# A change to a kernel

A Trainium2 kernel in raw Bass. Each change is traced through the code before it is run; then its result is given, and at the end why.

## The inputs

From the reference program:

~~~python
D_MODEL = 1024
BATCH = 1
SEQ = 256
DEPTH = 2
N_A_LAYERS = DEPTH // 2
N_B_LAYERS = DEPTH - N_A_LAYERS
D_FF = 2816
CHUNK = 128
GMLP_HALF = 2 * D_MODEL
GMLP_GROUPS = 16
GMLP_GROUP_DIM = GMLP_HALF // GMLP_GROUPS
N_HEADS = 8
QK_NOPE = 128
QK_ROPE = 64
V_DIM = 128
KV_RANK = 256
Q_RANK = 512
Q_BLOCK = 128
ROPE_THETA = 10000.0
RMS_EPS = 1e-6
LN_EPS = 1e-5
NEG_INF = -1e30
DEPTH_2 = 1
RET_HEADS = 4
RET_DK = 64
RET_DV = 128
RET_QK = RET_HEADS * RET_DK
RET_V = RET_HEADS * RET_DV
FOX_HEADS = 8
FOX_DH = 64
FOX_W = FOX_HEADS * FOX_DH
D_FF_2 = -(-8 * D_MODEL // (3 * 256)) * 256
ROPE_BASE = 10000.0
EPS = 1e-6
IN_SIZES = (RET_QK, RET_QK, RET_V, RET_V, FOX_W, FOX_W, FOX_W, FOX_HEADS, D_MODEL, D_MODEL)
IN_COLS = sum(IN_SIZES)
_drawn_inputs = setup_inputs
def setup_inputs(seed=0):
    out = dict(first_inputs(seed))
    for name, value in second_inputs(seed + 1).items():
        if name != "x":
            out[name + "_2"] = value
    return out
def setup_inputs(seed=0):
    import zlib
    import numpy as np
    out = dict(_drawn_inputs(seed))
    spreads = {}
    factors = {'ffn_post_g': 3.545,
     'mix_pre_g': 2.775,
     'gmlp_ln_g': 6.568,
     'gmlp_ln_b': 6.641,
     'gmlp_b_s': 4.179,
     'kv_norm_g': 4.416,
     'kv_a_norm_g': 4.601,
     'mla_q_norm_g': 8.0,
     'g_mix_2': 6.411,
     'g_ret_norm_2': 8.0,
     'g_fox_q_2': 8.0,
     'g_fox_k_2': 8.0,
     'g_ffn_2': 7.154}
    for name, (base, spread) in spreads.items():
        noise = np.random.default_rng([zlib.crc32(name.encode()), seed]).standard_normal(out[name].shape)
        drawn = base * np.exp(spread * noise) if base else spread * noise
        out[name] = __import__('jax').numpy.asarray(drawn.astype(out[name].dtype))
    for name, factor in factors.items():
        out[name] = (out[name] * factor).astype(out[name].dtype)
    return out
~~~

## The kernel

This version passes the check below. Parts that the changes do not touch are left out, as marked.

~~~python
from contextlib import ExitStack
import math
import numpy as np
import concourse.bass as bass
from concourse import mybir
ALU = mybir.AluOpType
ACT = mybir.ActivationFunctionType
AX_X = mybir.AxisListType.X
F32 = mybir.dt.float32
F32R = mybir.dt.float32r
I32 = mybir.dt.int32
P = 128
BANK = 512
SLOTS = 6
UNIT = 1024
RMS_EPS = 1e-6
LN_EPS = 1e-5
ROPE_BASE = 10000.0
# ... lines 19 to 22 left out
def shape_constants(s, rope, heads_r):
# ... lines 24 to 37 left out
    freq = (1.0 / (ROPE_BASE ** (np.arange(half, dtype=f) / f(half))).astype(f)).astype(f)
    ang = (np.arange(s, dtype=f)[:, None] * freq[None, :]).astype(f).astype(np.float64)
# ... lines 40 to 47 left out
def gate_up_tiles(gate, up, width):
    def tiled(w):
        stages, d, f = w.shape
        return w.reshape(stages, d // (2 * P), 2, P, f // width, width).transpose(0, 4, 1, 3, 2, 5)
    both = np.stack([tiled(gate), tiled(up)], axis=5)
    return np.ascontiguousarray(both.reshape(both.shape[:4] + (4 * width,)))
def laid_out(arrays):
    out = dict(arrays)
# ... lines 56 to 63 stand in the diff
    S, D = a["x"].shape[1:]
    TT = S // P
    KC = D // P
    F = a["ffn_w_down"].shape[2]
    NF = a["ffn_tiles"].shape[1]
    FT = F // NF
    HALF = a["gmlp_ln_g"].shape[-1]
    GROUPS = a["gmlp_w_s"].shape[1]
    GD = HALF // GROUPS
    R_KV = a["w_ukv"].shape[0]
    R_Q = a["mla_w_uq"].shape[1]
    ROPE = a["w_dkv"].shape[1] - R_KV
# ... lines 76 to 88 left out
    with ctx:
        def sb(name, shape, dt=F32):
            return ctx.enter_context(nc.sbuf_tensor(name, shape, dt))
        sems = {}
        def sem(name):
            if name not in sems:
                sems[name] = ctx.enter_context(nc.semaphore(name))
            return sems[name]
        raw = sb("raw", [P, SLOTS, UNIT])
        whi = sb("whi", [P, SLOTS, UNIT], F32R)
        wlo = sb("wlo", [P, SLOTS, UNIT], F32R)
# ... lines 100 to 109 left out
        gcol = sb("gcol", [P, P])
# ... lines 111 to 116 left out
        ps = ctx.enter_context(nc.psum_tensor("ps", [P, 8, BANK], F32))
        def view(at, *dims):
            n = math.prod(dims)
            v = arena[:, at:at + n]
            names = "abcd"[:len(dims)]
            if len(dims) == 1:
                return v
# ... lines 124 to 134 stand in the diff
        krope2 = view(640, TT, 2, ROPE)
        krt2 = view(12800, 2, S)
        knt = view(1152, H, S)
        v_mla = view(3200, TT, H * P)
        qlat = view(5248, TT, R_Q)
        qnt = view(6272, H, S)
        qrope = view(8320, TT, H, ROPE)
        qrt = view(9344, H // 2, S)
        rope_t = view(10368, 2, H * RH)
# ... lines 144 to 191 left out
        def root(name, scale, eps, n=1, signals=1, halves=1):
# ... lines 193 to 195 left out
        def pre(k, t):
# ... lines 197 to 226 left out
        raw_in = [sem(f"raw_in{i}") for i in range(SLOTS)]
# ... lines 228 to 251 left out
        def _(sp):
            use = [0] * SLOTS
            def take(s):
                use[s] += 1
                return use[s] - 1
            def load(s, n, dst, src):
                if not (isinstance(n, int) and n == 0):
                    sp.wait_ge(lo_done[s], n)
                sp.dma_start(dst, src).then_inc(raw_in[s], 16)
            def pair(s):
                return raw[:, s, :].rearrange("p (c n) -> p c n", c=2)
            def gate_up(s, n, tiles, j):
                load(s, n, raw[:, s, :], tiles[bass.ds(j, 1), s, :, :].rearrange("a p n -> p (a n)"))
            def rows(s, n, w, c):
                wc = w[:, bass.ds(c, 1), :].rearrange("p c n -> p (c n)")
                load(s, n, raw[:, s, :], wc)
            def chunked(w):
                return w.rearrange("(c p) n -> p c n", p=P)
            def ffn_first(tiles, slots=range(4)):
                for s in slots:
                    gate_up(s, take(s), tiles, 0)
            ffns = [0]
# ... lines 274 to 280 stand in the diff
                    for s in range(4):
                        gate_up(s, take(s), tiles, 1)
                ahead, behind = [n - 1 for n in use[:4]], [n - 1 for n in use[4:]]
                parts = len(between) + 1
                for part in range(parts):
                    with sp.Fori(1 + part * (NF - 2) // parts, 1 + (part + 1) * (NF - 2) // parts) as j:
                        for s in range(4):
                            gate_up(s, j + ahead[s], tiles, j + 1)
                        for f in range(2):
                            rows(4 + f, j + behind[f], down, j * 2 + f)
                    if part < len(between):
                        between[part]()
                for s in range(SLOTS):
                    use[s] += NF - 2
                xraw = extra(ffns[0])
                ffns[0] += 1
                for f in range(2):
                    sp.dma_start(xraw[:, f, :], down[:, 2 * NF - 2 + f, :]).then_inc(sem(f"end_in{f}"), 16)
                if following:
                    following()
# ... lines 301 to 305 left out
            def wide(w, col0, tiles):
                base = list(use)
                with sp.Fori(0, tiles) as i:
                    for s in range(4):
                        tile512(s, i + base[s], w, i * BANK + col0)
                for s in range(4):
                    use[s] += tiles
            def one_tile(w, col):
                return lambda: [tile512(s, take(s), w, col) for s in range(4)]
            def all_rows(slots, w):
                for c, s in enumerate(slots):
# ... lines 317 to 336 stand in the diff
            def load_post(g):
                k = posts[0]
                if k >= 2:
                    sp.wait_ge(sem("h_new"), 4 * (k - 1))
# ... lines 341 to 349 stand in the diff
                sp.dma_start(sin2[:], a["c_sin"].rearrange("(t p) d -> p t d", p=P)).then_inc(sem("rope2_in"), 16)
                sp.dma_start(bfor[:], a["b_forget_2"][0].partition_broadcast(P)).then_inc(sem("bfor_in"), 16)
            def load_ln(dst, src, half):
                cut = slice(half * HALF // 2, (half + 1) * HALF // 2)
                sp.dma_start(dst[:, cut], src[0, cut].partition_broadcast(P)).then_inc(sem("ln_in"), 16)
            w_in = chunked(a["gmlp_w_in"][0])
            ffn_rest(a["ffn_tiles"][0], a["ffn_w_down"][0, 0],
# ... lines 357 to 372 left out
            ffn(a["ffn_tiles"][1], a["ffn_w_down"][0, 1],
                (lambda: load_post(a["ffn_post_g"][0, 1]), lambda: load_post(a["ffn_post_g"][1, 0])), all_dkv)
            ukv = chunked(a["w_ukv"])
            def ukv_unit(i):
                s = UKV[i]
                w = ukv[:, i % 2, (i // 2) * UNIT:(i // 2 + 1) * UNIT]
                load(s, take(s), raw[:, s, :], w)
            ukv_unit(0)
            ukv_unit(1)
# ... lines 382 to 388 stand in the diff
                load(s, take(s), raw[:, s, 0:768], w)
            all_rows(WO, chunked(a["mla_w_o"][0]))
            w_in2 = chunked(a["w_in_2"][0])
            ffn(a["ffn_tiles"][3], a["ffn_w_down"][1, 1],
                (lambda: load_post(a["ffn_post_g"][1, 1]),), one_tile(w_in2, MIX2[0]))
            s = 4
            load(s, take(s), raw[:, s, 0:8 * KC].rearrange("p (c n) -> p c n", c=KC), w_in2[:, :, Z_F:Z_F + 8])
            def mix2_tiles(first, last):
                for n in range(first, last):
                    one_tile(w_in2, MIX2[n])()
            mix2_tiles(1, 3)
            sp.wait_ge(sem("h_new"), 24)
            sp.dma_start(upto, a["c_upto"]).then_inc(sem("cum_c_in"), 16)
            sp.dma_start(ones, a["c_ones"]).then_inc(sem("cum_c_in"), 16)
# ... lines 403 to 408 left out
            sp.dma_start(decay, a["c_decay"].rearrange("p (h n) -> p h n", h=HR)).then_inc(sem("decay_in"), 16)
            sp.dma_start(gret, a["g_ret_norm_2"][0].partition_broadcast(P)).then_inc(sem("gret_in"), 16)
            def selectors(pad, base):
                for e in range(2):
                    at_ = base[e]
                    sp.dma_start(pad[at_:at_ + 32, e::2, :], a["c_sel"][:, e::2, :]).then_inc(sem("sel_in"), 16)
            selectors(qpad, (64, 0))
            mix2_tiles(4, 7)
            sp.wait_ge(*sums("foxk", 1))
# ... lines 418 to 428 left out
            ffn(a["ffn_tiles"][4], a["w_down_2"][0])
            for n, (t, at, width) in enumerate(ENDS):
                sp.wait_ge(sem("h_new"), 29 + n)
                cut = slice(at, at + width)
                sp.dma_start(out[0, t * P:(t + 1) * P, cut], h[:, t, cut]).then_inc(sem("out_done"), 16)
            sp.wait_ge(sem("out_done"), 16 * len(ENDS))
        @block.gpsimd
        def _(pool):
# ... lines 437 to 443 left out
            step(nc.gpsimd.affine_select(out=ident[:], in_=ident[:], compare_op=ALU.is_ge, fill=0.0, base=0,
                                         pattern=[[-1, P]], channel_multiplier=1))
            nc.gpsimd.affine_select(out=ident[:], in_=ident[:], compare_op=ALU.is_ge, fill=0.0, base=0,
                                    pattern=[[1, P]], channel_multiplier=-1).then_inc(sem("ident_made"), 1)
# ... lines 448 to 455 stand in the diff
                if halves == 2:
                    step(nc.gpsimd.tensor_scalar(total, total, st("s_" + name)[:, 1:2], eps, ALU.add, ALU.add))
                else:
                    step(nc.gpsimd.tensor_scalar(total, total, scale, eps, ALU.mult, ALU.add))
# ... lines 460 to 462 left out
        def _(act):
            use = [0] * SLOTS
            seen = {}
            own = [0]
            def count(name, by=1):
# ... lines 468 to 474 stand in the diff
                    for c in range(2):
                        cut, k = slice(c * BANK, c * BANK + (width or BANK)), gain_col[gain] + 2 * s + c
                        ins = nc.scalar.activation(whi[:, s, cut], raw[:, s, cut], ACT.Copy, scale=gcol[:, k:k + 1])
                elif each is not None:
                    ins = nc.scalar.activation(whi[:, s, 0:width], raw[:, s, 0:width], ACT.Copy, scale=gcol[:, each:each + 1])
                else:
                    ins = nc.scalar.copy(whi[:, s, 0:width or UNIT], raw[:, s, 0:width or UNIT])
                ins.then_inc(hi_done[s], 1)
            def take(s):
                use[s] += 1
                return use[s] - 1
            def highs(slots, gain=None, width=None):
                for s in slots:
                    high(s, take(s), gain, width)
            def following(gain=None, width=None):
                return lambda s: high(s, take(s), gain, width)
# ... lines 491 to 495 left out
            def ffn_first(name, pre):
                more = following(name)
                act.wait_ge(*rooted(pre + "0"))
                tile0()
                gated_tile(0, pre)
                for s in range(3):
                    more(s)
                act.wait_ge(*rooted(pre + "1"))
# ... lines 504 to 510 stand in the diff
                def first_hidden(j=0):
                    act.wait_ge(sem("hid_full"), b + j + 1)
                    nc.scalar.copy(hthi[:].rearrange("p c n -> p (c n)"), ps[:, 6, :]).then_inc(sem("ht_high"), 1)
                def place_blocks(j):
                    act.wait_ge(sem("hid_blocks"), j + (turned + 1 - early))
                    for i in range(2):
                        for k in range(4):
                            out = hid_turned[32 * k:32 * k + 32, :].rearrange("p (ct i x) -> p i ct x", ct=4, i=4)[:, i]
                            ins = nc.scalar.copy(out, hid_blocks[32 * i:32 * i + 32, k * P:(k + 1) * P].rearrange(
                                "p (ct x) -> p ct x", ct=4))
                    ins.then_inc(sem("hid_turned"), 1)
                def turned_hidden(j):
                    act.wait_ge(sem("hid_direct"), j + (turned + 1 - early))
                    act.wait_ge(sem("hid_turned"), j + (turned + 1 - early))
                    nc.scalar.copy(hthi[:].rearrange("p c n -> p (c n)"), hid_turned).then_inc(sem("ht_high"), 1)
                def turned_tile(t):
# ... lines 527 to 531 left out
                    for f in range(2 * t):
                        act.wait_ge(*latest(4 + f))
                        nc.scalar.copy(hthi[:, f, cut], ps[:, 6 + f, 0:P]).then_inc(sem("ht_high"), 1)
                def tile(j, last=turned_hidden):
                    for s in range(3):
                        high(s, j + base[s], name)
                    act.wait_ge(slot_used[3], j + base[3])
# ... lines 539 to 541 left out
                    if last is turned_hidden:
                        place_blocks(j)
                        act.wait_ge(slot_used[5], j + base[5])
                        turned_hidden(j)
                    for s in (4, 5):
                        high(s, j + base[s])
                    if last is first_hidden:
                        first_hidden(j)
                if early:
                    first_hidden()
# ... lines 552 to 557 stand in the diff
                with act.Fori(2 if amid else 1, NF - 1) as j:
                    tile(j)
                for s in range(SLOTS):
                    use[s] += NF - 2
                n = count("ffns")
                xraw = extra(n - 1)
                for f in range(2):
                    act.wait_ge(sem(f"end_in{f}"), 16 * n)
                    nc.scalar.copy(xhi[:, f, :], xraw[:, f, :]).then_inc(sem("x_high"), 1)
# ... lines 567 to 584 left out
            def squares(src, name, t, part):
                if sum_before[name]:
                    act.wait_ge(sem("sum_ready"), sum_before[name])
                nc.scalar.activation(sq_out[:, 0:src.shape[-1]] if part is None
                                     else sq_out[:, part * BANK:(part + 1) * BANK], src, ACT.Square,
                                     scale=square_scale.get(name, 1.0), accum_out=st("s_" + name)[:, part or 0:(part or 0) + 1]).then_inc(sem("sum_ready"), 1)
# ... lines 591 to 640 left out
            def wide(pairs, gain, root, func, dst, then, opening, between=None):
                base = list(use)
                def tile(i, par, more, first=False):
                    def evacuate(t):
                        return nc.scalar.activation(dst(t, i * 1024 + par * BANK), ps[:, 4 + 2 * par + t, :], func,
                                                    scale=st(f"r_{root}{t}"))
                    if first:
                        act.wait_ge(*rooted(root + "0"))
                        tile0()
                        evacuate(0)
                    for s in range(3):
                        more(s)
                    if first:
                        act.wait_ge(*rooted(root + "1"))
                    act.wait_ge(slot_used[3], i * 2 + (base[3] + par))
                    for t in range(1 if first else 0, TT):
                        ins = evacuate(t)
                    ins.then_inc(sem("wide_read"), 1)
                    more(3)
                def more(i, par):
                    return lambda s: high(s, i * 2 + (base[s] + par), gain)
                tile(0, 0, more(0, 0), opening)
                tile(0, 1, more(0, 1))
                if between:
                    between()
                if pairs > 2:
                    with act.Fori(1, pairs - 1) as i:
                        for par in range(2):
                            tile(i, par, more(i, par))
                tile(pairs - 1, 0, more(pairs - 1, 0))
                for s in range(4):
                    use[s] += 2 * pairs - 1
                tile(pairs - 1, 1, then)
            act.dma_start(gcol[:, 0:row], a["gain_cols"]).then_inc(sem("gcol_in"), 16)
            act.wait_ge(sem("pool_own"), 1)
            nc.scalar.activation(st("table"), half_neg[:, 0:1], ACT.Silu)
# ... lines 677 to 691 stand in the diff
                act.wait_ge(sem(f"x_in{t}"), 16)
# ... lines 693 to 702 stand in the diff
            act.wait_ge(*rooted("pre_ffn001"))
# ... lines 704 to 723 stand in the diff
                               ).then_inc(sem("flip_high"), 1)
                if r < 2:
                    highs([4 + r])
                if r >= 2 and r < 7:
                    highs(W_OUT[2 * r + 2:2 * r + 4])
            done = latest(W_OUT[-1])
            after_rows("post_mix0", "pre_ffn01", done, following("ffn01"))
            ffn_first("ffn01", "pre_ffn01")
            highs([4, 5])
            rest = ffn_rest("ffn01", "pre_ffn01", following("kv", R_KV + ROPE))
# ... lines 734 to 737 left out
            def ckv_out(t):
                act.wait_ge(*rooted(f"pre_kv{t}"))
                nc.scalar.activation(ckv[:, t, :], ps[:, t, 0:R_KV + ROPE], ACT.Copy,
                                     scale=st(f"r_pre_kv{t}")).then_inc(sem("ckv_ready"), 1)
# ... lines 742 to 753 left out
            nc.scalar.copy(kthi[:, 8:10, :].rearrange("p c n -> p (c n)"), ps[:, 6, :]).then_inc(sem("flip_high"), 1)
            act.wait_ge(sem("krt_full"), 1)
            for e in range(2):
                own = slice(64 * e, 64 * e + 64)
                nc.scalar.copy(krt2[own, e, :], ps[own, 7, 0:S]).then_inc(sem("krt_ready"), 1)
# ... lines 759 to 775 left out
            rest = ffn_rest("ffn10", "pre_kv", following("mix1"))
# ... lines 777 to 779 left out
            def q_out(t):
                act.wait_ge(*rooted(f"pre_mix1{t}"))
                nc.scalar.activation(qlat[:, t, :], ps[:, 4 + t, :], ACT.Copy,
                                     scale=st(f"r_pre_mix1{t}")).then_inc(sem("qlat_ready"), 1)
# ... lines 784 to 819 left out
            def exponentials(kind, scale_of, probs, turned_probs, sums_of, after=None):
                for i in range(H + 1):
                    if i < H:
                        act.wait_ge(sem(kind + "_max_ready"), i + 1)
                        for t in range(TT):
                            blk = probs[:, i % 3, 0:P] if t == 0 else probs[:, i % 3, P:3 * P]
                            ins = nc.scalar.activation(blk, blk, ACT.Exp, bias=st(f"{kind}_nmax{i}", TT)[:, t:t + 1],
                                                       scale=scale_of(t), accum_out=sums_of(i, t))
# ... lines 828 to 857 left out
            rest = ffn_rest("ffn11", "pre_ffn11", following("mix2"))
# ... lines 859 to 866 left out
            def mix2_out(n, t, func=ACT.Copy):
                return nc.scalar.activation(z[:, t, MIX2[n]:MIX2[n] + BANK], ps[:, MIX2_BANK[n] + t, :], func,
                                            scale=st(f"r_pre_mix2{t}"))
# ... lines 870 to 884 left out
            for n in range(1, 4):
                for s in range(2):
                    more(s)
                if n == 3:
                    act.wait_ge(sem("f_turned"), 1)
                    for t in range(TT):
                        ins = nc.scalar.activation(st("f16", 32)[:, 16 * t:16 * t + 16], ps[:, 1, 16 * t:16 * t + 16], ACT.Copy,
                                                   scale=st(f"r_pre_mix2{t}"))
                    ins.then_inc(sem("f_ready"), 1)
                more(2)
                if n == 3:
                    act.wait_ge(sem("logf_x"), 1)
                    nc.scalar.activation(logf[:, 1, :], logf[:, 1, :], ACT.Exp, scale=-1.0).then_inc(sem("logf_e"), 1)
# ... lines 898 to 900 left out
                if n == 2:
                    act.wait_ge(*f_done)
                    nc.scalar.copy(f_t, ps[0:16, 0, 0:S]).then_inc(sem("f_read"), 1)
# ... lines 904 to 945 left out
            def fox_probs(i):
                act.wait_ge(sem("fox_pt_full"), i + 1)
                nc.scalar.copy(pt2_sb[:, i % 2, :], ps[:, 6, 0:3 * P]).then_inc(sem("fox_pt_ready"), 1)
# ... lines 949 to 1008 left out
        def _(dve):
# ... lines 1010 to 1015 left out
            def mark(ins):
                own[0] += 1
                ins.then_inc(sem("dve_own"), 1)
            def settle():
                dve.wait_ge(sem("dve_own"), own[0])
            def f32(x):
                return x.bitcast(F32)
            def low(s, n, gain=None, width=None, each=None):
                dve.wait_ge(hi_done[s], n + 1)
                if gain is not None:
                    for c in range(2):
                        cut, k = slice(c * BANK, c * BANK + (width or BANK)), gain_col[gain] + 2 * s + c
                        ins = nc.vector.scalar_tensor_tensor(out=wlo[:, s, cut], in0=raw[:, s, cut], scalar=gcol[:, k:k + 1],
                                                             in1=f32(whi[:, s, cut]), op0=ALU.mult, op1=ALU.subtract)
                elif each is not None:
                    ins = nc.vector.scalar_tensor_tensor(out=wlo[:, s, 0:width], in0=raw[:, s, 0:width],
                                                         scalar=gcol[:, each:each + 1], in1=f32(whi[:, s, 0:width]),
                                                         op0=ALU.mult, op1=ALU.subtract)
                else:
                    w = slice(0, width or UNIT)
                    ins = nc.vector.tensor_tensor(wlo[:, s, w], raw[:, s, w], f32(whi[:, s, w]), ALU.subtract)
                ins.then_inc(lo_done[s], 1)
            def take(s):
                use[s] += 1
                return use[s] - 1
            def lows(slots, gain=None, width=None):
                for s in slots:
                    low(s, take(s), gain, width)
            def following(gain=None, width=None):
                return lambda s: low(s, take(s), gain, width)
# ... lines 1046 to 1063 left out
            def ffn_first(name, pre):
                more = following(name)
                count("tile0_done")
                gated_tile(0, pre, count("silu_done"))
                for s in range(3):
                    more(s)
                gated_tile(1, pre, count("silu_done"))
                more(3)
# ... lines 1072 to 1078 stand in the diff
                    nc.vector.tensor_tensor(htlo[:].rearrange("p c n -> p (c n)"), ps[:, 6, :],
                                            f32(hthi[:]).rearrange("p c n -> p (c n)"), ALU.subtract
                                            ).then_inc(sem("ht_low"), 1)
# ... lines 1082 to 1096 left out
                def tile(j, turned=turned_hidden):
# ... lines 1098 to 1104 left out
                    if turned is turned_hidden:
                        hid_direct()
                        turned_hidden(j)
                    for s in (4, 5):
                        low(s, j + base[s])
                    if turned is first_hidden:
                        first_hidden(j)
                if first_turns[name]:
# ... lines 1113 to 1118 stand in the diff
                with dve.Fori(2 if amid else 1, NF - 1) as j:
                    tile(j)
                for s in range(SLOTS):
# ... lines 1122 to 1152 left out
            def renew(name, t, halves=(0, 1)):
                dve.wait_ge(*rooted(f"{name}{t}"))
                settle()
                for half in halves:
                    cut = slice(half * BANK, (half + 1) * BANK)
                    nc.vector.scalar_tensor_tensor(out=h[:, t, cut], in0=fg[:, t, cut], scalar=st(f"r_{name}{t}"),
                                                   in1=h[:, t, cut], op0=ALU.mult, op1=ALU.add).then_inc(sem("h_new"), 1)
# ... lines 1160 to 1216 left out
            def wide(pairs, gain, then):
                base = list(use)
                with dve.Fori(0, pairs - 1) as i:
                    for par in range(2):
                        for s in range(4):
                            low(s, i * 2 + (base[s] + par), gain)
                for s in range(4):
                    use[s] += 2 * pairs - 2
                for s in range(4):
                    low(s, take(s), gain)
                for s in range(4):
                    then(s)
# ... lines 1229 to 1249 left out
            k = gain_col["ffn00"]
            for s in range(4):
                for c, done in enumerate((sem("chunk_low"), lo_done[s])):
                    dve.wait_ge(sem("xt_high"), 2 * s + c + 1)
                    nc.vector.tensor_tensor(ktlo[:, 2 * s + c, :], xt[:, 2 * s + c, :], f32(kthi[:, 2 * s + c, :]), ALU.subtract
                                            ).then_inc(sem("xt_low"), 1)
                    if c:
                        dve.wait_ge(hi_done[s], take(s) + 1)
# ... lines 1258 to 1264 stand in the diff
            count("tile0_done")
            for s in range(3):
                more(s)
# ... lines 1268 to 1280 stand in the diff
                mark(nc.vector.tensor_scalar(whole, whole, ROUND, -ROUND, ALU.add, ALU.add))
                settle()
                src = ang
                for part in TWO_PI:
                    for t in range(TT):
                        mark(nc.vector.scalar_tensor_tensor(out=dst[:, t, :], in0=whole[:, t, :], scalar=-part,
                                                            in1=src[:, t, :], op0=ALU.mult, op1=ALU.add))
                    settle()
                    src = dst
# ... lines 1290 to 1297 stand in the diff
            V_TILES = HALF // BANK
            for k in range(2 * V_TILES):
                if k + 1 < 2 * V_TILES:
                    lows([0, 1, 2, 3], "mix0")
                else:
                    lows([0, 1, 2])
# ... lines 1304 to 1315 left out
                if V_TILES - 1 <= k < V_TILES - 1 + 2 * TT:
                    t, second = divmod(k - V_TILES + 1, 2)
# ... lines 1318 to 1320 left out
                    else:
                        dve.wait_ge(*rooted("ln"))
                        settle()
                        nc.vector.scalar_tensor_tensor(out=v_sb[:, t, :], in0=v_sb[:, t, :], scalar=st("r_ln")[:, t:t + 1],
                                                       in1=ln_b, op0=ALU.mult, op1=ALU.add).then_inc(sem("v_ready"), 1)
# ... lines 1326 to 1350 left out
            rest = ffn_rest("ffn01", "pre_ffn01", following("kv", R_KV + ROPE))
# ... lines 1352 to 1361 left out
            for t in range(TT):
                ins = nc.vector.tensor_tensor_reduce(out=fg[:, t, 0:R_KV], in0=ckv[:, t, 0:R_KV], in1=ckv[:, t, 0:R_KV],
                                                     scale=1.0, scalar=0.0, op0=ALU.mult, op1=ALU.add,
# ... lines 1365 to 1367 left out
            dve.wait_ge(sem("rope_ready"), 1)
# ... lines 1369 to 1395 left out
            rest = ffn_rest("ffn10", "pre_kv", following("mix1"))
# ... lines 1397 to 1426 left out
            def softmax(kind, probs, after, first):
# ... lines 1428 to 1434 left out
                def normed(i):
# ... lines 1436 to 1440 left out
                    nc.vector.tensor_scalar(probs[:, i % 3, P:3 * P], probs[:, i % 3, P:3 * P], rcp[:, 1:2], None,
                                            ALU.mult).then_inc(sem(kind + "_p_ready"), 1)
# ... lines 1443 to 1475 left out
            rest = ffn_rest("ffn11", "pre_ffn11", following("mix2"))
            after_ffn("post_ffn11", 5, rest)
            dve.wait_ge(raw_in[4], 16 * use[4] + 16)
# ... lines 1479 to 1513 left out
            nc.vector.scalar_tensor_tensor(out=logf[:, 1, :], in0=logf[:, 0, :], scalar=-1.0, in1=logf[:, 0, :],
                                           op0=ALU.mult, op1=ALU.max).then_inc(sem("logf_x"), 1)
# ... lines 1516 to 1556 left out
            def spread(e):
                nk, nq = (slice(64, 96), slice(96, 128)) if e == 0 else (slice(0, 32), slice(32, 64))
                nc.vector.tensor_scalar(kpad[nk, e::2, :], cumt[nk, :].unsqueeze(1).to_broadcast([32, 4, S]),
                                        -1.0, None, ALU.mult).then_inc(sem("bias_ready"), 1)
# ... lines 1561 to 1584 left out
            for t in range(TT):
                rt = ro_t[:, t, :].rearrange("p (h n) -> p h n", h=HR)
                nc.vector.tensor_tensor(rt, rt, st("r_ret")[:, HR * t:HR * (t + 1)].unsqueeze(2).to_broadcast([P, HR, P]),
                                        ALU.mult).then_inc(sem("ro_ready"), 1)
# ... lines 1589 to 1595 left out
            def fox_out(half):
# ... lines 1597 to 1602 left out
                for t in range(TT):
                    rcp = st("fox_rcp", TT * H)[:, t * H + half * 4:t * H + half * 4 + 4]
                    nc.vector.tensor_tensor(
                        z[:, t, Z_QF + half * S:Z_QF + (half + 1) * S].rearrange("p (h d) -> p h d", h=4),
                        ps[:, 7, t * S:(t + 1) * S].rearrange("p (h d) -> p h d", h=4),
                        rcp.unsqueeze(2).to_broadcast([P, 4, 64]), ALU.mult).then_inc(sem("fo_ready"), 1)
# ... lines 1609 to 1677 left out
        def _(pe):
# ... lines 1679 to 1696 left out
            def take(s):
                use[s] += 1
                return use[s] - 1
            def turn(bank, src, chunks=4):
                for c in range(chunks):
                    ins = nc.tensor.transpose(ps[:, bank, c * P:(c + 1) * P], src(c), ident[:])
                return ins
            def flip(t, src, banks=(6, 7), ready=None):
                for b, bank in enumerate(banks):
                    if ready:
                        ready(b)
                    turn(bank, lambda c: src(4 * b + c, t)).then_inc(sem("flip_full"), 1)
# ... lines 1709 to 1726 left out
            def opening(k, n_of, width=BANK, bank=4, between=None):
                base = seen["kt_ready"] - 2
                for t in range(TT):
                    for s in range(4):
                        made(s, n_of(s))
                        if s % 2 == 0:
                            pe.wait_ge(sem("kt_ready"), base + 2 * t + s // 2 + 1)
# ... lines 1734 to 1758 left out
            def end_rows(slots, chunks, k, turned=0):
                tail = range(chunks - 4, chunks)
                for t in range(TT):
# ... lines 1762 to 1767 left out
                    for half in range(2):
                        for c in tail[2:]:
                            if t == 0 and half == 0:
                                made(slots[c], take(slots[c]))
                                if turned:
                                    pe.wait_ge(sem("kt_ready"), turned)
# ... lines 1774 to 1786 left out
            def first_tile():
                for s in range(4):
                    n = take(s)
                    for c in range(2):
                        k = 2 * s + c
                        high, low = slot(s, lambda x: x[:, c * BANK:(c + 1) * BANK])
# ... lines 1793 to 1815 left out
            def ffn_rest(following=None, flip_free=None, down_free=None, amid=None, early=0, apart=False):
                b, b_ht = seen.get("hid_ready", 0), seen.get("ht_low", 0)
                base = [n - 1 for n in use[:4]] + [n + (1 if amid else 0) for n in use[4:]]
# ... lines 1819 to 1832 left out
                def gate_up(j, t):
                    for s in range(4):
                        made(s, j + base[s])
                        for c in range(2):
                            k = 2 * s + c
                            ins = product(ps[:, 4 + t, :], kt(k, t), slot(s, lambda x: x[:, c * BANK:(c + 1) * BANK]),
                                          k == 0, k == KC - 1)
                        if t:
                            ins.then_inc(slot_used[s], 1)
                    return ins
# ... lines 1843 to 1878 left out
                gate_up(last, 0).then_inc(sem("tile0_done"), 1)
# ... lines 1880 to 1905 left out
            def wide(pairs, k=None, between=None):
                base, b = list(use), seen.get("wide_read", 0)
                def tile(i, par, first=False):
                    pe.wait_ge(sem("wide_read"), i * 2 + (b + par + 1))
                    if first:
                        opening(k, lambda s: base[s])
                    else:
                        tile_product(lambda s: i * 2 + (base[s] + par), bank=4 + 2 * par)
                tile(0, 0, k is not None)
                tile(0, 1)
                if between:
                    between()
                with pe.Fori(1, pairs) as i:
                    for par in range(2):
                        tile(i, par)
                for s in range(4):
                    use[s] += 2 * pairs
                count("wide_read", 2 * pairs)
            def warm(n):
# ... lines 1925 to 1942 stand in the diff
                                           v_sb[:, :, g * GD:(g + 1) * GD], start=True, stop=True)
                ins.then_inc(sem("spatial_full"), 1)
            def gmlp_out(r):
# ... lines 1946 to 1970 left out
            pe.wait_ge(sem("kt_ready"), kt_base + GROUPS // 2 - 1)
# ... lines 1972 to 2016 left out
            ffn_rest(flip_free=(sem("knt_ready"), 4), down_free=(sem("v_read"), 2), following=4, amid=lambda: keys_values(1), early=first_turns["ffn10"])
# ... lines 2018 to 2070 left out
            def attention(kind, scores, output, probs, probs_ready, turned_probs, filler):
                def turn_probs(i):
# ... lines 2073 to 2075 left out
                    turn(6, lambda b: probs[:, i % 3, b * P:(b + 1) * P], 3).then_inc(sem(kind + "_pt_full"), 1)
# ... lines 2077 to 2341 left out
~~~

## The check

Each version is built for the chip and then run in the instruction-level simulator with its race detector on. The run must end, and the outputs must be finite and agree with the reference within bounds. A version can fail by a data race, a semaphore race, a deadlock, NaN or inf, wrong values, a read of memory that it has not written, or a refusal by the build. The simulator fills memory that was never written with NaN and refuses most reads of bytes that still belong to an earlier tile. The race detector takes semaphore waits and drains, with what follows from them, as order. Queue order serves between TensorE's matmuls and transposes, except in the row-tile case below; on another engine it does not order a compute instruction's write after an earlier compute instruction's read, whatever the distance. It also counts as data races, when nothing orders them, two engines on one PSUM bank and 32-partition quadrant, reads included; two matmuls from different row tiles of one tiling mode into one bank and quadrant; and two Pool instructions in which different Q7 cores both read or both write the same 16 partitions, the cores being counted from each operand's start partition. A wait on an engine's compute instruction covers its earlier compute instructions. Most reads of SBUF or PSUM bytes last written under another tensor's name are refused, padding included.

## Change 1, to the kernel above

~~~diff
--- before.py
+++ after.py
@@ -56,8 +56,11 @@
     gates, ups = (np.concatenate([out.pop(n).reshape(-1, *out[n2].shape[-2:]), out.pop(n2)])
                   for n, n2 in (("ffn_w_gate", "w_gate_2"), ("ffn_w_up", "w_up_2")))
     out["ffn_tiles"] = gate_up_tiles(gates, ups, 256)
-    out["x_turned"] = np.ascontiguousarray(out["x"][0].T.reshape(-1, P, out["x"].shape[1]).transpose(1, 0, 2))
+    turned = out["x"][0].T.reshape(-1, P, out["x"].shape[1]).transpose(1, 0, 2)
+    first = out["ffn_tiles"][0, 0].transpose(1, 0, 2).reshape(P, turned.shape[1], -1)
+    out["opening"] = np.ascontiguousarray(np.concatenate([turned, first], axis=2))
     out["gain_cols"] = np.ascontiguousarray(np.concatenate([out.pop(n).reshape(-1, P) for n in GAINS]).T)
+    out["gmlp_w_s"] = np.ascontiguousarray(out["gmlp_w_s"][0].transpose(2, 0, 1))
     out["positions"] = np.ascontiguousarray(out["positions"][0].reshape(-1, P).T)
     return out
 def build(nc, a, out):
@@ -124,11 +127,12 @@
             return v.rearrange(f"p ({' '.join(names)}) -> p {' '.join(names)}", **dict(zip(names[1:], dims[1:])))
         vu = view(0, TT, 2 * HALF)
         v_sb, u_sb = vu[:, :, 0:HALF], vu[:, :, HALF:2 * HALF]
-        ws_sb, wst = view(8192, GROUPS, P), view(10240, GROUPS, P)
+        wst = view(10240, GROUPS, P)
         ln_g, ln_b = view(12288, HALF), view(14336, HALF)
         freq = view(256, RH)
         posf = view(320, TT)
-        xt = view(4096, KC, S)
+        opened = view(4096, KC, S + 2 * FT)
+        xt, first_raw = opened[:, :, 0:S], opened[:, :, S:S + 2 * FT]
         ang, turns, red, whole = view(384, TT, RH), view(448, TT, RH), view(512, TT, RH), view(576, TT, RH)
         pos_i = sb("pos_i", [P, TT], I32)
         ckv = view(0, TT, R_KV + ROPE)
@@ -274,7 +278,7 @@
             def ffn_rest(tiles, w_down, between=(), following=None, second=None):
                 down = chunked(w_down)
                 if second:
-                    second(lambda s: gate_up(s, take(s), tiles, 1))
+                    second(tiles)
                 for f in range(2):
                     rows(4 + f, take(4 + f), down, f)
                 if not second:
@@ -317,20 +321,14 @@
                     rows(s, take(s), w, c)
             def tokens(t):
                 return a["x"][0, t * P:(t + 1) * P, :]
-            first = a["ffn_tiles"][0]
-            take(0)
-            for c, landed in enumerate((sem("chunk_in"), raw_in[0])):
-                cut = slice(c * BANK, (c + 1) * BANK)
-                sp.dma_start(xt[:, c, :], a["x_turned"][:, c, :]).then_inc(sem(f"xt_in{c}"), 16)
-                sp.dma_start(raw[:, 0, cut], first[0, 0, :, cut]).then_inc(landed, 16)
-            for s in range(1, 4):
-                sp.dma_start(xt[:, 2 * s:2 * s + 2, :], a["x_turned"][:, 2 * s:2 * s + 2, :]).then_inc(sem(f"xt_in{s + 1}"), 16)
-                gate_up(s, take(s), first, 0)
-            def second_tile(gate_up_slot):
+            for k in range(KC):
+                sp.dma_start(opened[:, k, :], a["opening"][:, k, :]).then_inc(sem(f"chunk_in{k}"), 16)
+            def second_tile(tiles):
                 for s in range(4):
-                    gate_up_slot(s)
-                    if s in (1, 2):
-                        sp.dma_start(h[:, s - 1, :], tokens(s - 1)).then_inc(sem(f"x_in{s - 1}"), 16)
+                    use[s] = 2
+                    gate_up(s, 0, tiles, 1)
+                    if s < 2:
+                        sp.dma_start(h[:, s, :], tokens(s)).then_inc(sem(f"x_in{s}"), 16)
                 sp.dma_start(freq, a["c_freq"]).then_inc(sem("pos_in"), 16)
                 sp.dma_start(pos_i[:], a["positions"]).then_inc(sem("pos_in"), 16)
             posts = [0]
@@ -341,9 +339,8 @@
                 sp.dma_start(gpost[:, k % 2, :], g.partition_broadcast(P)).then_inc(sem(f"gpost_in{k % 2}"), 16)
                 posts[0] += 1
             def load_ws(half):
-                sp.wait_ge(sem("rope_ready"), 1)
                 g = slice(half * GROUPS // 2, (half + 1) * GROUPS // 2)
-                sp.dma_start(ws_sb[:, g, :], a["gmlp_w_s"][0, g].rearrange("g t c -> t g c")).then_inc(sem("ws_in"), 16)
+                sp.dma_start(wst[:, g, :], a["gmlp_w_s"][:, g, :]).then_inc(sem("ws_in"), 16)
             def load_constants():
                 sp.dma_start(mask[:], a["c_mask"]).then_inc(sem("mask_in"), 16)
                 sp.dma_start(cos2[:], a["c_cos"].rearrange("(t p) d -> p t d", p=P)).then_inc(sem("rope2_in"), 16)
@@ -382,7 +379,7 @@
             ffn_first(a["ffn_tiles"][2])
             ffn_rest(a["ffn_tiles"][2], a["ffn_w_down"][1, 0],
                      (lambda: load_post(a["mix_post_g"][1]),), one_tile(chunked(a["mla_w_dq"][0]), 0),
-                     lambda gate_up_slot: [gate_up_slot(s) for s in range(4)] + [ukv_unit(2), ukv_unit(3)])
+                     lambda tiles: [gate_up(s, take(s), tiles, 1) for s in range(4)] + [ukv_unit(2), ukv_unit(3)])
             uq = chunked(a["mla_w_uq"][0])
             for i, s in enumerate(UQ):
                 w = uq[:, i % 4, (i // 4) * 768:(i // 4 + 1) * 768]
@@ -448,8 +445,8 @@
             for name, n, scale, eps, signals, halves in roots:
                 if name == "post_ffn000":
                     pool.wait_ge(sem("ws_in"), 32)
-                    nc.gpsimd.affine_select(out=ws_sb, in_=ws_sb, compare_op=ALU.is_ge, fill=0.0, base=0,
-                                            pattern=[[0, GROUPS], [-1, P]], channel_multiplier=1
+                    nc.gpsimd.affine_select(out=wst, in_=wst, compare_op=ALU.is_ge, fill=0.0, base=0,
+                                            pattern=[[0, GROUPS], [1, P]], channel_multiplier=-1
                                             ).then_inc(sem("ws_masked"), 1)
                 pool.wait_ge(*sums(name, signals))
                 total = st("s_" + name)[:, 0:n]
@@ -468,7 +465,7 @@
                 seen[name] = seen.get(name, 0) + by
                 return seen[name]
             def high(s, n, gain=None, width=None, each=None):
-                act.wait_ge(raw_in[s], n * 16 + 16)
+                act.wait_ge(raw_in[s], n * 16 + (0 if s < 4 else 16))
                 if not (isinstance(n, int) and n == 0):
                     act.wait_ge(slot_used[s], n)
                 if gain is not None:
@@ -504,7 +501,7 @@
                 act.wait_ge(slot_used[3], use[3])
                 gated_tile(1, pre)
                 more(3)
-            def ffn_rest(name, pre, then=None, amid=None):
+            def ffn_rest(name, pre, then=None, amid=None, opened=None):
                 base, b = [n - 1 for n in use], seen.get("hid_full", 0)
                 early = first_turns[name]
                 turned = seen.get("hid_turned", 0)
@@ -552,6 +549,8 @@
                 else:
                     place_blocks(0)
                     turned_hidden(0)
+                if opened:
+                    opened()
                 if amid:
                     tile(1, first_hidden)
                     amid()
@@ -677,15 +676,12 @@
             k = gain_col["ffn00"]
             for s in range(4):
                 for c, done in enumerate((sem("chunk_high"), hi_done[s])):
-                    act.wait_ge(sem(f"xt_in{s + 1 if s else c}"), 16)
+                    act.wait_ge(sem(f"chunk_in{2 * s + c}"), 16)
                     nc.scalar.copy(kthi[:, 2 * s + c, :], xt[:, 2 * s + c, :]).then_inc(sem("xt_high"), 1)
-                    if s or c:
-                        act.wait_ge(raw_in[s], 16)
-                    else:
+                    if s == c == 0:
                         act.wait_ge(sem("gcol_in"), 16)
-                        act.wait_ge(sem("chunk_in"), 16)
                     cut = slice(c * BANK, (c + 1) * BANK)
-                    nc.scalar.activation(whi[:, s, cut], raw[:, s, cut], ACT.Copy, scale=gcol[:, k + 2 * s + c:k + 2 * s + c + 1]
+                    nc.scalar.activation(whi[:, s, cut], first_raw[:, 2 * s + c, :], ACT.Copy, scale=gcol[:, k + 2 * s + c:k + 2 * s + c + 1]
                                          ).then_inc(done, 1)
                 take(s)
             def x_squares(t):
@@ -693,10 +689,10 @@
                 squares(h[:, t, :], f"pre_ffn00{t}", t, None)
             first_done, more = latest(3), following("ffn00")
             more(0)
+            x_squares(0)
             more(1)
-            x_squares(0)
+            x_squares(1)
             more(2)
-            x_squares(1)
             act.wait_ge(*rooted("pre_ffn000"))
             tile0()
             gated_tile(0, "pre_ffn00", 2)
@@ -704,20 +700,15 @@
             act.wait_ge(*first_done)
             gated_tile(1, "pre_ffn00", 2)
             more(3)
-            highs([4, 5])
+            highs([4])
+            row5 = take(5)
             def rotations():
                 act.wait_ge(sem("ang_ready"), 2)
                 nc.scalar.activation(rcos[:], turns, ACT.Sin)
                 nc.scalar.activation(rsin[:], red, ACT.Sin).then_inc(sem("rope_ready"), 1)
-            rest = ffn_rest("ffn00", "pre_ffn00", following("mix0"), rotations)
+            rest = ffn_rest("ffn00", "pre_ffn00", following("mix0"), rotations, lambda: high(5, row5))
             after_ffn("post_ffn00", "pre_mix0", rest)
-            def spatial_weights():
-                for r in range(GROUPS // 4):
-                    act.wait_ge(sem("wst_full"), r + 1)
-                    nc.scalar.copy(wst[:, 4 * r:4 * r + 4, :].rearrange("p g t -> p (g t)"), ps[:, r, :]
-                                   ).then_inc(sem("wst_ready"), 1)
-            wide(4, "mix0", "pre_mix0", ACT.Gelu_apprx_tanh, lambda t, c: vu[:, t, bass.ds(c, BANK)], following(), True,
-                 spatial_weights)
+            wide(4, "mix0", "pre_mix0", ACT.Gelu_apprx_tanh, lambda t, c: vu[:, t, bass.ds(c, BANK)], following(), True)
             for r in range(GROUPS // 2):
                 act.wait_ge(sem("flip_full"), count("flip_full"))
                 nc.scalar.copy(kthi[:, 2 * r:2 * r + 2, :].rearrange("p c n -> p (c n)"), ps[:, 6 + r % 2, :]
@@ -1072,7 +1063,7 @@
                 if not first_turns[name]:
                     hid_turn(seen["silu_done"])
                     hid_direct()
-            def ffn_rest(name, pre, then=None, amid=None):
+            def ffn_rest(name, pre, then=None, amid=None, opened=None):
                 base, b, b_ht = [n - 1 for n in use], seen["silu_done"] - 2, seen.get("ht_high", 0)
                 def first_hidden(j=0):
                     dve.wait_ge(sem("ht_high"), b_ht + j + 1)
@@ -1113,6 +1104,8 @@
                     first_hidden()
                 else:
                     turned_hidden(0)
+                if opened:
+                    opened()
                 if amid:
                     tile(1, first_hidden)
                     amid()
@@ -1258,7 +1251,7 @@
                     else:
                         dve.wait_ge(sem("chunk_high"), s + 1)
                     cut = slice(c * BANK, (c + 1) * BANK)
-                    nc.vector.scalar_tensor_tensor(out=wlo[:, s, cut], in0=raw[:, s, cut],
+                    nc.vector.scalar_tensor_tensor(out=wlo[:, s, cut], in0=first_raw[:, 2 * s + c, :],
                                                    scalar=gcol[:, k + 2 * s + c:k + 2 * s + c + 1],
                                                    in1=f32(whi[:, s, cut]), op0=ALU.mult, op1=ALU.subtract).then_inc(done, 1)
             more = following("ffn00")
@@ -1268,13 +1261,8 @@
             for t in range(TT):
                 gated_tile(t, "pre_ffn00", count("silu_done"), 2)
             more(3)
-            lows([4, 5])
-            dve.wait_ge(sem("pos_in"), 32)
-            mark(nc.vector.tensor_copy(posf, pos_i[:]))
-            settle()
-            for t in range(TT):
-                mark(nc.vector.tensor_scalar(ang[:, t, :], freq, posf[:, t:t + 1], None, ALU.mult))
-            settle()
+            lows([4])
+            row5 = take(5)
             def reduced(quarter, dst):
                 mark(nc.vector.tensor_scalar(whole, ang, 1.0 / (2.0 * math.pi), quarter, ALU.mult, ALU.add))
                 settle()
@@ -1290,8 +1278,16 @@
                 mark(nc.vector.tensor_scalar(dst, dst, quarter * 2.0 * math.pi, PI_DOWN, ALU.add, ALU.min))
                 settle()
                 nc.vector.tensor_scalar(dst, dst, -PI_DOWN, None, ALU.max).then_inc(sem("ang_ready"), 1)
-            reduced(0.25, turns)
-            rest = ffn_rest("ffn00", "pre_ffn00", following("mix0"), lambda: reduced(0.0, red))
+            def first_angles():
+                low(5, row5)
+                dve.wait_ge(sem("pos_in"), 32)
+                mark(nc.vector.tensor_copy(posf, pos_i[:]))
+                settle()
+                for t in range(TT):
+                    mark(nc.vector.tensor_scalar(ang[:, t, :], freq, posf[:, t:t + 1], None, ALU.mult))
+                settle()
+                reduced(0.25, turns)
+            rest = ffn_rest("ffn00", "pre_ffn00", following("mix0"), lambda: reduced(0.0, red), first_angles)
             after_ffn("post_ffn00", 0, rest)
             count("tile0_done")
             mv = st("mv", 16).rearrange("p (k two) -> p k two", two=2)
@@ -1925,18 +1921,14 @@
                 for _ in range(n):
                     nc.tensor.matmul(ps[:, 0, 0:P], fg[:, 1, 0:P], fg[:, 1, 0:P], start=True, stop=True)
             pe.wait_ge(sem("warm_ready"), 1)
-            warm(20)
+            warm(12)
             first_tile()
             pe.wait_ge(sem("ident_made"), 1)
             ffn_rest(1, early=first_turns["ffn00"], apart=True)
-            def spatial_weights():
-                pe.wait_ge(sem("ws_masked"), 1)
-                for r in range(GROUPS // 4):
-                    turn(r, lambda c: ws_sb[:, 4 * r + c, :]).then_inc(sem("wst_full"), 1)
-            wide(4, 1, spatial_weights)
+            wide(4, 1)
             pe.wait_ge(sem("v_ready"), TT)
             pe.wait_ge(sem("wide_read"), 2 + 7)
-            pe.wait_ge(sem("wst_ready"), 4)
+            pe.wait_ge(sem("ws_masked"), 1)
             def spatial(r):
                 for g in (2 * r, 2 * r + 1):
                     ins = nc.tensor.matmul(ps[:, 4 + r % 2, (g % 2) * S:(g % 2) * S + S], wst[:, g, :],
~~~

### Trace

1. The hunks, in order.
- `laid_out`: `x_turned` becomes `opening`, and `gmlp_w_s` is stored transposed.
- Views: `ws_sb` goes; `opened`, with parts `xt` and `first_raw`, sits at 4096.
- SP `ffn_rest`: `second(tiles)`.
- SP opening: eight DMAs on `chunk_in0..7`, `second_tile` with `use[s] = 2`, `load_ws` into `wst` without the `rope_ready` wait, and the ffn10 lambda.
- Pool: the mask acts on `wst`.
- ACT: the `raw_in` threshold, the `opened` hook, first chunks read from `first_raw`, `x_squares` earlier, row 5 later, `spatial_weights` gone.
- DVE: `first_raw`, the `opened` hook, row 5 and the angles later.
- PE: `warm(12)`, no transposes into banks 0-3, a wait on `ws_masked`.

2. Do the host shapes fit? `ffn_tiles[0, 0]` is (4, 128, 1024). After transpose and reshape it is (128, 8, 512), where chunk 2s+c is half c of slot s, exactly the old `cut`. `turned` is (128, 8, 256). Concatenated, this gives (128, 8, 768). With FT = 256, `S + 2 * FT` = 768 matches `opened`. `a["opening"][:, k, :]` is a [128, 768] block on both sides.

3. Is `GROUPS = a["gmlp_w_s"].shape[1]` still right? The array was (1, 16, 128, 128) and is now (128, 16, 128), so axis 1 remains 16. `wst[:, g, :]` and `a["gmlp_w_s"][:, g, :]` are both [128, 8, 128] for each half. This closes.

4. Where does `opened` end? 4096 + 8*768 = 10240. `wst` occupies 10240 to 12288 and `ln_g` starts at 12288, so these views only touch. Positions and angles end at 640. `vu` (0 to 8192) overlaps `opened`, but it is written by the gelu of mix0, behind `rooted("pre_mix0...")`. That root follows the whole of ffn00, hence PE's use of the first `wlo` and so the DVE reads of `first_raw`.

5. First chunks. ACT waits `chunk_in{2s+c}` at 16, copies `xt` and writes `whi` from `first_raw`. One DMA carries both, so one wait covers both. DVE waits `xt_high`, then `hi_done[s]` or `chunk_high`, each incremented by ACT after that wait, so its reads of `xt` and `first_raw` follow the DMA. Each semaphore has one DMA in flight. New names are eight; `chunk_in`, `xt_in0..4`, `wst_full` and `wst_ready` disappear, which is eight as well, so the semaphore count does not grow.

6. Counts on `raw_in[0..3]`. The first tile no longer raises them.
- SP: `gate_up(s, 0, tiles, 1)` passes n = 0, so no wait, and raises `raw_in[s]` to 16. Nothing used `raw[:, s]` earlier in the printed code.
- ACT `more(s)`: `take(s)` gives n = 1; the wait is 1*16 + 0 = 16, and `slot_used[s]` >= 1.
- SP loop: `use` = 2, `ahead` = 1, j = 1 gives n = 2 and `lo_done[s]` >= 2: the opening low plus the low of tile 1. The raw slot is then free. ACT's n = 2 waits 32. The last trip j = NF-2 loads with n = NF-1, and ACT waits 16*(NF-1), reached by NF-1 loads.
The later stages keep the same offset of one. Could a hidden direct wait on `raw_in[0..3]` keep the old total? The one printed outside `high` is on `raw_in[4]`, whose formula is unchanged; lines left out cannot be checked.

7. Is `n = 0` ever passed to the new `high` for s < 4? The opening loop calls `take(s)` for all four slots, so the first `more` gets 1. No `high` with a zero threshold precedes its data.

8. Row 5. ACT and DVE call `row5 = take(5)` before `ffn_rest`, so `use[5]` = 1 and `base[5]` = 0 as before. `high(5, 0)` waits `raw_in[5]` >= 16 and `low(5, 0)` waits `hi_done[5]` >= 1. Tile 1 follows with n = 1. SP still issues the row load right after the second tile.
Could a cycle arise? ACT reaches `opened()` after `first_hidden()` or `turned_hidden(0)`. Those wait on the hidden tile 0, which uses gate and up slots only. The down product needs `hthi`, so it needs that step before row 5 in any case. PE's order around `made(5)` is left out.

9. Angles. DVE runs `first_angles` in `opened()` and `reduced(0.0, red)` in `amid()`, after `tile(1, first_hidden)`. ACT's `ang_ready` >= 2 stands in its own `amid`, also after tile 1. DVE's part waits on row 5's high, which ACT does before its tile 1, so neither blocks the other. `pos_in` >= 32 precedes the reads of `freq` and `pos_i`. Each `mark` that a later step reads is followed by `settle()`, and `reduced` is unchanged.

10. Earlier squares: `x_squares(0)` now comes after `more(0)`, and SP issues the token DMA s right after slot s, so `x_in0` does not depend on anything later. The sums keep their order. The place of `sq_out` is left out.

11. Mask. Formerly partition t, free c, keep t - c >= 0. Now partition c, free (g, t), with coefficients -1 on the partition and +1 on t: again keep t - c >= 0. As stationary operand, `wst[c, t]` gives the sum over c of w[t, c] v[c], the same product as after the old transpose. Pool touches SBUF only, and `ws_in` >= 32 means both DMAs landed.

12. Removed waits. PE waited `wst_ready` 4 before `spatial`; now `ws_masked` 1, raised by Pool after its mask. That orders DMA, mask and matmul. Did `wst_ready` protect banks 0-3? Its transposes and copies are gone from both engines. The reads of ffn00's output in those banks precede the writes of `renew` and the flips that feed `kt_ready`, for which `opening` waits.

13. Does the DMA into `wst` during ffn00 meet a tenant? `load_ws` lost its `rope_ready` wait. Among printed views nothing live in ffn00 uses 10240 to 12288; `rope_t` and `qrt` belong to later stages. `extra(0)` (2048 columns for `xraw`) is defined in lines left out, so its place is unknown and supports no finding.

14. `warm(12)` only shortens a chain in bank 0; `first_tile` waits on its operands itself.

15. Weighing: every printed count, order, shape and index closes. The riskiest new access is the DMA into `wst`, closed towards its reader by `pe.wait_ge(sem("ws_masked"), 1)`; the residue is unseen tenants of the arena. The forecast is a pass.

Verdict before the run: it passes the check (chance of passing: 80 in 100).

### Result

The version passed the check. It also gave the right result on a Trainium2 chip.

## Why change 1 passed

A near version failed with a semaphore race:

~~~text
SemaphoreRace: Activation (I-1384) waits for semaphore $100 raw_in0 >= 16, which can be met by SP (I-53) (incremented it to 16) and also by SP (I-60) (incremented it to 32): on hardware the wait may pass after either.
~~~

From that version to this one:

~~~diff
--- before.py
+++ after.py
@@ -323,6 +323,5 @@
                 return a["x"][0, t * P:(t + 1) * P, :]
             for k in range(KC):
-                sp.dma_start(opened[:, k, :], a["opening"][:, k, :]).then_inc(raw_in[k // 2] if k % 2 else sem(f"chunk_in{k // 2}"),
-                                                                            16)
+                sp.dma_start(opened[:, k, :], a["opening"][:, k, :]).then_inc(sem(f"chunk_in{k}"), 16)
             def second_tile(tiles):
                 for s in range(4):
@@ -467,5 +466,5 @@
                 return seen[name]
             def high(s, n, gain=None, width=None, each=None):
-                act.wait_ge(raw_in[s], n * 16 + 16)
+                act.wait_ge(raw_in[s], n * 16 + (0 if s < 4 else 16))
                 if not (isinstance(n, int) and n == 0):
                     act.wait_ge(slot_used[s], n)
@@ -678,5 +677,5 @@
             for s in range(4):
                 for c, done in enumerate((sem("chunk_high"), hi_done[s])):
-                    act.wait_ge(*((raw_in[s], 16) if c else (sem(f"chunk_in{s}"), 16)))
+                    act.wait_ge(sem(f"chunk_in{2 * s + c}"), 16)
                     nc.scalar.copy(kthi[:, 2 * s + c, :], xt[:, 2 * s + c, :]).then_inc(sem("xt_high"), 1)
                     if s == c == 0:
~~~

The place most easily broken is the opening of slot 0. `use[s] = 2` with `gate_up(s, 0, tiles, 1)` makes SP issue the second tile's load with n = 0, so without any wait.

In the near version the odd opening chunks also incremented `raw_in[k // 2]`. Two unordered SP DMAs therefore raised `raw_in0` to 16 and to 32 while ACT waited `(raw_in[s], 16)`. The message names that wait, I-1384, and the increments I-53 and I-60. These are likely the k = 1 opening DMA and slot 0's second-tile load.

This version gives each chunk its own semaphore: `.then_inc(sem(f"chunk_in{k}"), 16)`. The second tile is then the first increment of `raw_in[s]`, and ACT waits for `n * 16 + (0 if s < 4 else 16)` = 16 at n = 1. The next load, j = 1, has n = 2 and waits `lo_done[s]` >= 2. The second low follows ACT's `high`, which follows that wait, so the increment to 32 cannot meet it.

The message shows a wait that either of two increments can meet; the rule, where DMAs raise the semaphore: an increment that a wait did not count must be ordered after the wait, or after the increments that it counted. The Trainium skill's DMA page gives the same hazard on hardware: two DMAs in flight on one semaphore can fill its count before the first has landed. Harm by the near version on a chip is not run.

The trace in hindsight. The forecast was right. Step 6 decided it, with step 5: one DMA per opening semaphore, then n = 1 waiting 16 and n = 2 loading only after `lo_done[s]` >= 2. Step 6 used that last wait to show the raw slot free; it did not ask whether another increment could meet ACT's wait, which the same line also closes.



Steps 6, 8, 10 and 13 left points open on left-out lines: other `raw_in` waits, PE's order around row 5, `sq_out`, and `extra(0)` with the arena's tenants. The simulator pass settles that none of them fails the check. The chip result shows a right output there, not the absence of every race.

To carry over. When a first load is moved off a slot's semaphore, or a reload is issued without a wait, check each waited value: the next increment must be ordered after that wait or after the increments that it counted, and every later threshold must shift by the same count.
